# A change to a kernel

A Trainium2 kernel in raw Bass. Each change is traced through the code before it is run; then its result is given, and at the end why.

## The inputs

From the reference program:

~~~python
D_MODEL = 1024
BATCH = 1
SEQ = 512
DEPTH = 2
HEAD_DIM = 64
SB_HEADS = 4
MLA_HEADS = 4
RWKV_HEADS = 8
SB_WIDTH = SB_HEADS * HEAD_DIM
MLA_WIDTH = MLA_HEADS * HEAD_DIM
RWKV_WIDTH = RWKV_HEADS * HEAD_DIM
MIX_WIDTH = SB_WIDTH + MLA_WIDTH + RWKV_WIDTH
MLA_Q_LORA = 192
MLA_KV_LORA = 128
MLA_NOPE_DIM = 64
MLA_ROPE_DIM = 32
MLA_V_DIM = HEAD_DIM
ROPE_THETA = 10000.0
RWKV_DECAY_LORA = 64
RWKV_AAA_LORA = 64
RWKV_GATE_LORA = 128
RWKV_GN_EPS = 64e-5
SB_COLS = 3 * SB_WIDTH
MLA_COLS = MLA_Q_LORA + MLA_KV_LORA + MLA_ROPE_DIM
RWKV_COLS = 3 * RWKV_WIDTH + RWKV_DECAY_LORA + RWKV_AAA_LORA + RWKV_GATE_LORA
IN_COLS = SB_COLS + MLA_COLS + RWKV_COLS
D_FF = 2816
CONV_WIDTH = 3
Q_BLOCK = 128
LN_EPS = 1e-5
RMS_EPS = 1e-6
DEEPNORM_ALPHA = (2 * DEPTH) ** 0.25
DEEPNORM_BETA = (8 * DEPTH) ** -0.25
N_MIXERS = 2
N_LAYERS_A = (DEPTH + N_MIXERS - 1) // N_MIXERS
N_LAYERS_B = DEPTH // N_MIXERS
LRU_WIDTH = D_MODEL
LRU_HEADS = 4
CONV_WIDTH_2 = 4
LRU_C = 8.0
def setup_inputs(seed=0):
    out = dict(first_inputs(seed))
    for name, value in second_inputs(seed + 1).items():
        if name != "x":
            out[name + "_2"] = value
    return out
def setup_inputs(seed=0):
    import zlib
    import numpy as np
    out = dict(_drawn_inputs(seed))
    spreads = {}
    factors = {'mla_q_norm': 8.0,
     'mla_kv_norm': 8.0,
     'rwkv_w2': 8.0,
     'rwkv_a0': 7.211,
     'rwkv_k_k': 5.611,
     'rwkv_k_a': 4.78,
     'rwkv_gn_g': 8.0,
     'rwkv_gn_b': 8.0,
     'ffn_conv_b': 8.0,
     'norm_mix_g_2': 3.414,
     'lru_b_y_2': 8.0,
     'lru_b_in_2': 5.911,
     'lru_conv_b_2': 5.516,
     'lru_b_a_2': 8.0,
     'lru_b_x_2': 8.0,
     'lru_b_out_2': 22.199,
     'norm_ffn_g_2': 3.641,
     'pool_scale_2': 4.137}
    for name, (base, spread) in spreads.items():
        noise = np.random.default_rng([zlib.crc32(name.encode()), seed]).standard_normal(out[name].shape)
        drawn = base * np.exp(spread * noise) if base else spread * noise
        out[name] = __import__('jax').numpy.asarray(drawn.astype(out[name].dtype))
    for name, factor in factors.items():
        out[name] = (out[name] * factor).astype(out[name].dtype)
    return out
~~~

## The kernel

This version passes the check below. Parts that the changes do not touch are left out, as marked.

~~~python
from contextlib import ExitStack, contextmanager
import numpy as np
import concourse.bass as bass
from concourse import mybir
F32 = mybir.dt.float32
F32R = mybir.dt.float32r
I32 = mybir.dt.int32
ALU = mybir.AluOpType
ACT = mybir.ActivationFunctionType
AX_X = mybir.AxisListType.X
P = 128
S = 512
D = 1024
KT = D // P
# ... lines 15 to 32 left out
C_WO = 26
C_FFN = []
_s = C_WO + KT
# ... lines 36 to 40 left out
C_Y, C_IN, C_AX, C_OUT, C_F0 = 0, 8, 16, 20, 28
# ... lines 42 to 49 left out
class Place:
    def __init__(self, pair0, use0, special):
        self.pair0, self.use0, self.special = pair0, use0, special
    def chunk(self, s, i=0):
        return self.pair0 * 2 + s + i * 2
    def landed(self, s, i=0):
        return (self.pair0 + s // 2 + i + 1) * 16
    def use(self, s, i=0):
# ... lines 58 to 110 left out
class Chain:
# ... lines 112 to 116 left out
        wait = self.apart or type(self.eng).wait_ge
        wait(self.eng, self.sem, self.base + self.n)
    @contextmanager
    def loop(self, count, calls):
        base, n = self.base, self.n
        with self.eng.Fori(0, count) as i:
# ... lines 123 to 126 left out
def build(nc, x_in, stream, mod_stream, vecs1, vecs2, consts, out):
    ctx = ExitStack()
    with ctx:
# ... lines 130 to 159 left out
        norm_sum = at("norm_sum", [P, S], krv_at)
        norm_sq = at("norm_sq", [P, S], krv_at + 2048)
        sq = at("sq", [P, 2, S], krv_at + 4096)
# ... lines 163 to 250 left out
        dbank = [ctx.enter_context(nc.psum_tensor(f"dense{i}", [P, S], F32)) for i in range(2)]
        aux = [ctx.enter_context(nc.psum_tensor(f"aux{i}", [P, S], F32)) for i in range(6)]
# ... lines 253 to 268 left out
        pe_chunk = sem("pe_chunk")
# ... lines 270 to 275 left out
        dve_chain, act_chain, pool_chain = sem("dve_chain"), sem("act_chain"), sem("pool_chain")
        sq_ready, sums_tile, sums_pe = sem("sq_ready"), sem("sums_tile"), sem("sums_pe")
        var_ready, sd_ready, stat_ready, rows_pe = (sem("var_ready"), sem("sd_ready"),
                                                    sem("stat_ready"), sem("rows_pe"))
        n_mul, n_aff = sem("n_mul"), sem("n_aff")
# ... lines 281 to 341 left out
        def _(sp):
# ... lines 343 to 360 left out
            first = C_FFN[0][0]
            with sp.Fori(0, DEPTH) as layer:
                n0 = layer * LC + 2
                with sp.Fori(0, first // 2) as i:
# ... lines 365 to 367 left out
                with sp.Fori(0, MODS) as i:
                    for j in range(2):
                        load(n0 + first + i * 2 + j, j)
# ... lines 371 to 373 left out
                with sp.Fori(0, (LC - first) // 2 - MODS) as i:
                    for j in range(2):
                        load(n0 + first + 2 * MODS + i * 2 + j, j)
            with sp.Fori(0, LC2 // 2 - 1) as i:
# ... lines 378 to 384 left out
        def _(pe):
            def split_product(o, w, w_rows, k_rhs, first, last):
# ... lines 387 to 389 left out
                pe.matmul(o, a, h, start=first, stop=False)
                pe.matmul(o, a, l, start=False, stop=False)
                return pe.matmul(o, b, h, start=False, stop=last)
            def dense(pl, s, i, h, l, tiles=KT, tile_sem=None, tile_at=0, part=None):
                slot = s % 2
                pe.wait_ge(lo_done, pl.chunk(s, i) + 1)
# ... lines 396 to 401 left out
                if k == tiles - 1:
                    m.then_inc(pe_chunk, 1)
            def section(pl, s, count, h, l, tiles=KT, tile_sem=None, tile_at=0, extra=None,
                        late=None, part=None):
                for j in range(2):
                    dense(pl, s + j, 0, h, l, tiles, tile_sem if j == 0 else None, tile_at, part)
                    if late:
                        late(j)
                if count > 2:
                    with pe.Fori(1, count // 2) as i:
                        for j in range(2):
                            dense(pl, s + j, i, h, l, tiles)
                            if extra:
# ... lines 415 to 426 stand in the diff
                    for t in range(BLOCKS):
                        m = pe.matmul(aux[4 + n][:, t * P:(t + 1) * P],
                                      stat[:, 2 + n, t:t + 1].to_broadcast([P, P]),
                                      const("ident"), start=True, stop=True)
                m.then_inc(rows_pe, 1)
            def latent(L, pl):
                pe.wait_ge(in_landed, 32)
                pe.wait_ge(csq_ready, L + 1)
                pe.matmul(aux[0][:], const("ones"), csq[:, 0, :], start=True, stop=False)
                pe.matmul(aux[0][:], const("ones", slice(0, 64)), csq[0:64, 1, :],
                          start=False, stop=True)
                pe.matmul(aux[1][:], const("ones"), csq[:, 2, :], start=True, stop=True)\
                  .then_inc(c_ms, 1)
# ... lines 440 to 444 left out
                pe.wait_ge(lo_done, pl.chunk(C_UP + 1) + 1)
# ... lines 446 to 468 left out
                m.then_inc(pe_chunk, 2)
            def attention(L, pl):
# ... lines 471 to 508 left out
                def lora(n):
                    if n == 0:
                        pe.wait_ge(lo_done, pl.chunk(C_LORA) + 1)
                        pe.wait_ge(ll_ready, L * 2 + 2)
                    if n < 2:
                        pe.wait_ge(bank_free[n], pl.use(C_WO + n))
# ... lines 515 to 519 left out
                    split_product(dbank[n % 2][:], (slot, col), r, (xh[r, t, :], xl[r, t, :]),
                                  True, True).then_inc(lora_pe if n < 11 else pe_chunk, 1)
# ... lines 522 to 556 left out
            def recurrence_block(B, b, half):
# ... lines 558 to 561 left out
                for n, src in enumerate((Bh, K, V)):
                    for p in range(4):
                        m = pe.transpose(aux[n][:, p * P:(p + 1) * P], src[:, p, :],
# ... lines 565 to 608 left out
                for h in range(8):
                    pe.matmul(aux[0][:, h * 64:(h + 1) * 64], nT[:, 4 * (h % 2) + h // 2, :],
                              tV[:, h * 64:(h + 1) * 64], start=(h == 0), stop=False,
                              skip_group_check=True)
                for c in range(2):
# ... lines 614 to 616 left out
                    for p in range(4):
                        m = pe.matmul(aux[0][rows, p * P:(p + 1) * P], A[:, p, rows],
                                      s_in[:, p, :], start=False, stop=(p == 3),
                                      skip_group_check=True)
                    m.then_inc(u0_pe, 1)
                    for p in range(4):
                        cols = slice(p * P, (p + 1) * P)
                        pe.matmul(aux[2][:, cols], tK[rows, cols], tV[rows, cols],
                                  start=(p == 0), stop=False, skip_group_check=True)
# ... lines 626 to 633 left out
                    for p in range(4):
                        cols = slice(p * P, (p + 1) * P)
                        m = pe.matmul(aux[2][:, cols], tB[rows, cols], uu[rows, cols],
                                      start=False, stop=(p == 3), skip_group_check=True)
                    m.then_inc(s_pe, 1)
                for p in range(4):
# ... lines 640 to 642 left out
                    pe.matmul(o, uu[:, cols], lbT[:, p:p + 5:4, :], start=(p % 2 == 0),
                              stop=False, skip_group_check=True)
                    pe.matmul(o, tV[:, cols], lkT[:, p:p + 5:4, :], start=False, stop=False,
                              skip_group_check=True)
                    for c in range(2):
                        t = slice(64 * c, 64 * c + 64)
                        m = pe.matmul(o[:, :, t], st[:, (2 * half + c) % 4, p, :],
                                      R_now[:, p, t].unsqueeze(1).to_broadcast([P, 2, 64]),
                                      start=False, stop=(p % 2 == 1 and c == 1),
                                      skip_group_check=True)
                    if p % 2:
                        m.then_inc(y_pe, 1)
            def group_norm(L, pl):
                for q in range(2):
# ... lines 657 to 661 left out
                    dense(pl, C_WO + q, 0, xh, xl, part=range(4))
# ... lines 663 to 668 left out
            with pe.Fori(0, DEPTH) as L:
# ... lines 670 to 675 left out
                with pe.Fori(0, 2) as i:
# ... lines 677 to 679 left out
                section(pl, C_WO, KT, xh, xl, tile_sem=mixl_ready, tile_at=L * 8,
# ... lines 681 to 690 left out
                for g, tiles in enumerate(GROUPS1):
                    up, down = C_FFN[g]
# ... lines 693 to 695 left out
                    late = section(pl, down, KT, hidh, hidl, tiles, tile_sem=hidl_ready,
# ... lines 697 to 703 left out
            for h in range(4):
                pe.wait_ge(lo_done, pl.chunk(C_AX + h) + 1)
# ... lines 706 to 713 left out
                m.then_inc(pe_chunk, 1)
            section(pl, C_OUT, KT, xh, xl, tile_sem=xl_ready, tile_at=48)
            norm_sums(5, 6)
            H1 = H0 + 8
            def ffn2(c0, xl_at, hid_at):
                section(pl, c0, 8, xh, xl, tile_sem=xl_ready, tile_at=xl_at)
                section(pl, c0 + 8, 8, hidh, hidl, tile_sem=hidl_ready, tile_at=hid_at)
                with pe.Fori(1, GROUPS2) as g:
                    pg = Place(pl.pair0 + g * 8, [pl.use0[0] + g * 8, pl.use0[1] + g * 8],
                               pl.special)
                    with pe.Fori(0, 4) as i:
                        for j in range(2):
                            dense(pg, c0 + j, i, xh, xl)
                    for j in range(2):
                        dense(pg, c0 + 8 + j, 0, hidh, hidl, 8,
                              hidl_ready if j == 0 else None, hid_at + g * 8)
                    with pe.Fori(1, 4) as i:
                        for j in range(2):
                            dense(pg, c0 + 8 + j, i, hidh, hidl)
            ffn2(C_F0, 56, H1)
            norm_sums(6, 7)
            for c in range(2):
                pe.wait_ge(lo_done, pl.chunk(C_POOL + c) + 1)
# ... lines 737 to 744 left out
                m.then_inc(pe_chunk, 1)
            norm_sums(7, 8)
            ffn2(C_F1, 72, H1 + 32)
            norm_sums(8, 9)
        @block.scalar
        def _(act):
            chain = Chain(act, act_chain)
            def prepare(pl, s, i=0, lead=False):
                slot = s % 2
                act.wait_ge(w_landed[slot], pl.landed(s, i))
                if not lead:
                    act.wait_ge(pe_chunk, pl.chunk(s, i) - 1)
                act.activation(wh[:, slot].rearrange("p k m -> p (k m)"), raw[:, slot, :],
                               ACT.Copy).then_inc(hi_done, 1)
            def done(pl, s, i=0, more=True):
                if more:
# ... lines 761 to 770 stand in the diff
            def split_hi(dst, src):
                act.activation(dst, src, ACT.Copy).then_inc(xh_ready, 1)
            def layer_norm(k, g, b, then=None):
                norm_stats(k)
                for m in range(KT):
                    act.wait_ge(n_mul, 8 * k + m + 1)
                    act.activation(x[:, m, :], nt[:, m % 2, :], ACT.Identity,
                                   scale=vec(g, m), bias=vec(b, m)).then_inc(n_aff, 1)
# ... lines 779 to 787 stand in the diff
                if m in (0, 3):
                    prepare(place1(0), m % 2, 0, True)
            act.wait_ge(in_landed, 32)
            act.activation(cond[:], pv2[:, V2["c"]:V2["c"] + 8], ACT.Sigmoid)\
               .then_inc(cond_sig, 1)
            lam = pv2[:, V2["lam"]:V2["lam"] + 8]
            chain(act.activation(small[:, 0, :], lam, ACT.Abs))
            chain(act.activation(small[:, 0, :], small[:, 0, :], ACT.Exp, scale=-1.0))
            act.activation(small[:, 1, :], small[:, 0, :], ACT.Ln, bias=1.0).then_inc(lam_a, 1)
            def projections(L, pl):
                act.wait_ge(vecs_ready, L + 1)
                def keep_own(s, i, dst, col):
                    done(pl, s, i)
                    act.activation(dst, dbank[s % 2][:], ACT.Copy,
                                   scale=one_minus[:, bass.ds(col, 1)]).then_inc(shift_a, 1)
                for j in range(2):
                    keep_own(C_WAG + j, 0, wag[:, j, :], j)
                with act.Fori(0, 6) as i:
# ... lines 806 to 812 stand in the diff
                    done(pl, s)
                    act.activation(dst, dbank[s % 2][:], ACT.Copy)\
                       .then_inc(bank_free[s % 2], 1)
            def latent(L, pl):
                for s in (C_UP - 1, C_UP - 2):
                    act.wait_ge(bank_free[s % 2], pl.use(s) + 1)
                act.activation(csq[:, 0, :], cq[:, 0, :], ACT.Square)
                act.activation(csq[0:64, 1, :], cq[0:64, 1, :], ACT.Square)
                act.activation(csq[:, 2, :], ckv[:], ACT.Square).then_inc(csq_ready, 1)
                act.wait_ge(c_var, L + 1)
                act.activation(crs[:], crs[:], ACT.Ln).then_inc(c_sd, 1)
                act.wait_ge(c_sd, L * 2 + 1)
                act.activation(crs[:], crs[:], ACT.Exp, scale=-0.5).then_inc(c_sd, 1)
                act.wait_ge(vtok_pe, L + 1)
# ... lines 827 to 829 left out
                for n, (dst, src) in enumerate(((xh[:, 4, :], cq[:, 0, :]),
# ... lines 831 to 833 left out
                    act.activation(dst, src, ACT.Copy).then_inc(ch_ready, 1)
# ... lines 835 to 842 left out
                for s in (C_UP, C_UP + 1):
                    done(pl, s)
# ... lines 845 to 847 left out
            def attention(L, pl):
# ... lines 849 to 881 left out
                def lora_out(n):
                    p, src = n // 3, dbank[n % 2][:]
                    if n < 11:
                        act.wait_ge(lora_pe, L * 11 + n + 1)
                    else:
                        act.wait_ge(pe_chunk, pl.chunk(C_LORA) + 1)
                    if n % 3 == 0:
                        if p >= 2:
                            act.wait_ge(cum_ready, L * 4 + p - 1)
                        a = act.activation(decay[:, p % 2, :], src, ACT.Sigmoid,
                                           bias=vec("w0", p))
                    elif n % 3 == 1:
                        a = act.activation(aa[:, p, :], src, ACT.Sigmoid, bias=vec("a0", p))
                    else:
                        a = act.activation(gg[:, p, :], src, ACT.Copy)
                    a.then_inc(lora_read, 1)
                weights(0)
                for u in range(NU):
# ... lines 900 to 910 left out
                    if u == LORA_AT[-1] + 2:
                        done(pl, C_LORA)
# ... lines 913 to 926 left out
            def recurrence_block(B, b, last):
# ... lines 928 to 938 left out
                if not last:
# ... lines 940 to 944 left out
                if not last:
                    stage_block(b + 1, "A")
                for q in range(2):
                    act.wait_ge(y_pe, B * 2 + q + 1)
                    for g in range(2):
                        r = slice(64 * g, 64 * g + 64)
                        src = aux[3 + q][r, :].rearrange("q (p g t) -> q p g t", p=2, g=2)
                        a = act.activation(yy[r, 2 * q:2 * q + 2, bass.ts(b, P)],
                                           src[:, :, g, :], ACT.Copy)
                    a.then_inc(y_read, 1)
            def group_norm(L):
                for q in range(2):
                    for r in range(2):
                        k = L * 4 + 2 * q + r + 1
                        act.wait_ge(yc_ready, k)
                        act.activation(ysq[:, r, :], yc[:, r, :], ACT.Square)\
# ... lines 961 to 982 left out
            with act.Fori(0, DEPTH) as L:
                pl = place1(L)
                projections(L, pl)
                latent(L, pl)
                attention(L, pl)
                recurrence_inputs(L, pl)
                act.wait_ge(khat_ready, L + 1)
                act.wait_ge(rhat_ready, L + 1)
                stage_block(0, "KRV", False)
                act.wait_ge(bhat_ready, L + 1)
                stage_block(0, "B")
                act.wait_ge(hats_ready, L + 1)
                stage_block(0, "A")
                with act.Fori(0, BLOCKS - 1) as b:
# ... lines 997 to 1006 stand in the diff
                    with act.Fori(0, tiles) as i:
                        t = L * 22 + 8 * g + i
                        done(pl, up, i)
                        act.wait_ge(ua_zero, L + 1)
                        act.wait_ge(conv_done, t)
                        act.activation(ua[:, 2:S + 2], dbank[0][:], ACT.Copy)\
                           .then_inc(bank_free[0], 1)
                        act.wait_ge(conv_done, t + 1)
                        act.activation(gel[:], cv[:], ACT.Gelu, bias=vec("conv_b", 8 * g + i))\
# ... lines 1016 to 1026 stand in the diff
            act.wait_ge(n_aff, 32)
            def modulated(k, scale, bias, hi=True):
                act.wait_ge(fold_ready, 1)
                norm_stats(k)
                for m in range(KT):
                    act.wait_ge(n_mul, 8 * k + m + 1)
                    act.activation(nt[:, m % 2, :], nt[:, m % 2, :], ACT.Identity,
                                   scale=scale(m), bias=bias(m)).then_inc(n_aff, 1)
                    if hi:
                        act.wait_ge(n_aff, 8 * k + m + 1)
                        split_hi(xh[:, m, :], nt[:, m % 2, :])
            modulated(4, lambda m: small[:, 4, m:m + 1], lambda m: mod[:, 0, m:m + 1])
            with act.Fori(0, 4) as i:
                for j in range(2):
                    m = i * 2 + j
                    done(pl, C_Y + j, i)
                    act.activation(gate[:, m, :], dbank[j][:], ACT.Gelu_apprx_tanh,
                                   bias=vec2("b_y", m)).then_inc(bank_free[j], 1)
            with act.Fori(0, 4) as i:
                for j in range(2):
                    m = i * 2 + j
                    done(pl, C_IN + j, i)
# ... lines 1049 to 1054 left out
            def gates(h):
                done(pl, C_AX + h)
# ... lines 1057 to 1074 left out
                for t in range(2):
                    act.wait_ge(a_ready, 2 * h + t + 1)
                    act.wait_ge(m2_ready, 2 * h)
                    act.activation(nt[:, t, :], ga[:, o + t, :], ACT.Square)\
                       .then_inc(a2_ready, 1)
            def roots(h):
                o = 2 * (h % 2)
                for t in range(2):
                    act.wait_ge(m2_ready, 2 * h + t + 1)
                    act.activation(tb[o + t], tb[o + t], ACT.Sqrt).then_inc(m_ready, 1)
                for t in range(2):
                    act.wait_ge(h_ready, 2 * h + t + 1)
                    split_hi(xh[:, 2 * h + t, :], xc[:, 2 * h + t, :])
            gates(0)
            for h in range(1, 4):
                gates(h)
                roots(h - 1)
            roots(3)
            def gated_add(s, i, m, j, scale, bias, k):
# ... lines 1094 to 1107 stand in the diff
                def group(pg, h0, stats, end):
                    with act.Fori(0, 4) as i:
                        for j in range(2):
                            done(pg, c0 + j, i)
                            t = h0 + i * 2 + j
                            act.wait_ge(hf_ready, t)
                            act.activation(gel[:], dbank[j][:], ACT.Relu)\
                               .then_inc(bank_free[j], 1)
                            hidden_hi(hf_ready, t + 1, i * 2 + j, j)
                    def down(i, more):
# ... lines 1118 to 1127 stand in the diff
                g = GROUPS2 - 1
                group(Place(pl.pair0 + g * 8, [u + g * 8 for u in pl.use0], pl.special),
                      hid0 + g * 8, True, last)
            ffn2(C_F0, 5, 0, 0, False)
            norm_stats(6)
            def modulate(m):
                act.wait_ge(n_mul, 8 * 6 + m + 1)
                act.activation(nt[:, m % 2, :], nt[:, m % 2, :], ACT.Identity,
                               scale=small[:, 9, m:m + 1], bias=mod[:, 1, m:m + 1])\
                   .then_inc(n_aff, 1)
            modulate(0)
            for m in range(KT):
                if m + 1 < KT:
                    modulate(m + 1)
                act.wait_ge(pooled_ready, m + 1)
                split_hi(xh[:, m, :], hp[:, m % 2, :])
            for c in range(2):
                done(pl, C_POOL + c)
                for o in range(4):
                    m = 4 * c + o
                    if m >= 2:
                        act.wait_ge(y_add, 8 + m - 1)
# ... lines 1150 to 1157 stand in the diff
                act.wait_ge(n_mul, 8 * 8 + m + 1)
                act.activation(x[:, m, :], nt[:, m % 2, :], ACT.Copy,
                               scale=vec2("final_g", m)).then_inc(out_tile, 1)
        @block.vector
        def _(dve):
            chain = Chain(dve, dve_chain)
            tt, stt, ts = dve.tensor_tensor, dve.scalar_tensor_tensor, dve.tensor_scalar
            MUL, ADD, SUB = ALU.mult, ALU.add, ALU.subtract
            def prepare(n, slot):
                dve.wait_ge(hi_done, n + 1)
                tt(wl[:, slot].rearrange("p k m -> p (k m)"), raw[:, slot, :],
                   wh[:, slot].rearrange("p k m -> p (k m)").bitcast(F32), SUB)\
                    .then_inc(lo_done, 1)
            def done(pl, s, i=0, more=True):
                n = pl.chunk(s, i)
# ... lines 1173 to 1178 stand in the diff
                dve.wait_ge(sums_pe, k + 1)
                mean, ex2, var, inv = stat[:, 0, 0:4], stat[:, 0, 4:8], stat[:, 1, 0:4], \
                    stat[:, 2, 0:4]
                if centred:
                    chain(ts(stat[:, 0, :], aux[4][:, 0:8], 1.0 / D, None, MUL))
                    chain(stt(var, mean, -1.0, mean, MUL, MUL))
                    chain(tt(var, var, ex2, ADD))
                    ts(inv, var, 0.0, eps, ALU.max, ADD).then_inc(var_ready, 1)
                else:
                    ts(inv, aux[4][:, 4:8], 1.0 / D, eps, MUL, ADD).then_inc(var_ready, 1)
                dve.wait_ge(sd_ready, k + 1)
                if centred:
                    chain(dve.reciprocal(inv, inv))
                    stt(stat[:, 3, 0:4], mean, -1.0, inv, MUL, MUL).then_inc(stat_ready, 1)
# ... lines 1193 to 1195 left out
            def normal(m, centred):
                if centred:
                    chain(tt(nt[:, m % 2, :], x[:, m, :], aux[4][:], MUL))
                    tt(nt[:, m % 2, :], nt[:, m % 2, :], aux[5][:], ADD).then_inc(n_mul, 1)
                else:
                    tt(nt[:, m % 2, :], x[:, m, :], aux[4][:], MUL).then_inc(n_mul, 1)
            def norm_tiles(centred, xh_at, source):
                normal(0, centred)
                for m in range(KT):
                    if m + 1 < KT:
                        if m and not centred:
                            dve.wait_ge(xl_ready, xh_at + m)
                        normal(m + 1, centred)
                    dve.wait_ge(xh_ready, xh_at + m + 1)
                    low(xl[:, m, :], source(m), xh[:, m, :], xl_ready)
            for m in range(KT):
                dve.wait_ge(xh_ready, m + 1)
                low(xl[:, m, :], x[:, m, :], xh[:, m, :], xl_ready)
                if m in (0, 3):
                    prepare(m % 2, m % 2)
# ... lines 1216 to 1224 left out
            def projections(L, pl):
                dve.wait_ge(vecs_ready, L + 1)
                def add_previous(s, i, dst, col, k):
                    prepare(pl.chunk(s, i) + 2, s % 2)
# ... lines 1229 to 1234 left out
                with dve.Fori(0, 6) as i:
# ... lines 1236 to 1238 left out
                for s in range(C_SB, C_UP):
                    prepare(pl.chunk(s) + 2, s % 2)
# ... lines 1241 to 1244 left out
            def latent(L, pl):
# ... lines 1246 to 1259 left out
                for n, (r, t, src) in enumerate(((slice(0, P), 4, cq[:, 0, :]),
# ... lines 1261 to 1263 left out
                    low(xl[r, t, :], src, xh[r, t, :], cl_ready)
# ... lines 1265 to 1270 left out
                for s in (C_UP, C_UP + 1):
                    prepare(pl.chunk(s) + 2, s % 2)
            def attention(L, pl):
# ... lines 1274 to 1308 left out
                for u in range(NU):
# ... lines 1310 to 1328 left out
                    if u == LORA_AT[-1] + 3:
                        prepare(pl.chunk(C_LORA) + 2, C_LORA % 2)
# ... lines 1331 to 1350 left out
            def recurrence_block(B, half):
                def turn(dst, src, hs):
                    return dve.transpose(dst[:, hs, :].rearrange("p h t -> p (h t)"),
                                         src[:, hs, :].rearrange("p h t -> p (h t)"))
# ... lines 1355 to 1394 left out
            def group_norm(L):
                for q in range(2):
# ... lines 1397 to 1404 left out
                        dve.wait_ge(gv_pe, L * 4 + 2 * q + r + 1)
                        ts(ysq[:, r, :], aux[2 + r][:], 1.0 / HD, GN_EPS, MUL, ADD)\
                            .then_inc(gvar_ready, 1)
                    for r in range(2):
                        dve.wait_ge(gsd_ready, L * 6 + 3 * q + 3)
                        tt(yc[:, r, :], yc[:, r, :], ysq[:, r, :], MUL).then_inc(gn_mul, 1)
                    for r in range(2):
                        p = 2 * q + r
                        dve.wait_ge(gn_aff, L * 4 + p + 1)
                        chain(tt(yc[:, r, :], yc[:, r, :], bv[:, p, :], ADD))
                        tt(yc[:, r, :], yc[:, r, :], gg[:, p, :], MUL).then_inc(yf_ready, 1)
                    for r in range(2):
                        p = 2 * q + r
# ... lines 1418 to 1423 stand in the diff
                else:
                    tt(x[:, m, :], x[:, m, :], dbank[s % 2][:], ADD)\
                        .then_inc(bank_free[s % 2], 1)
            with chain.loop(DEPTH, PER["layer"]) as L:
                pl = place1(L)
                projections(L, pl)
                latent(L, pl)
                attention(L, pl)
                recurrence_inputs(L, pl)
                with dve.Fori(0, 2) as i:
                    for half in range(2):
                        recurrence_block(L * 4 + i * 2 + half, half)
# ... lines 1436 to 1443 stand in the diff
                    up, down = C_FFN[g]
                    def mod_times_cond(off, i, j):
                        if g == 2:
                            return
                        pairs = L * MODS + (g * MODS + off) // 2 + i
                        dve.wait_ge(mod_landed[j], (pairs + 1) * 16)
                        tt(mraw[:, j], mraw[:, j], cond[:].unsqueeze(2)
                           .to_broadcast([P, KT, P]), MUL).then_inc(mod_mul, 1)
                    with chain.loop(tiles, 2) as i:
                        t = L * 22 + 8 * g + i
                        mod_times_cond(0, i, 0)
                        done(pl, up, i)
                        dve.wait_ge(bank_free[0], pl.use(up, i) + 1)
                        dve.wait_ge(gel_ready, t)
                        m = i + 8 * g
                        chain(ts(cv[:], ua[:, 2:S + 2], vec("conv2", m), None, MUL))
                        chain(stt(cv[:], ua[:, 1:S + 1], vec("conv1", m), cv[:], MUL, ADD))
                        stt(cv[:], ua[:, 0:S], vec("conv0", m), cv[:], MUL, ADD)\
                            .then_inc(conv_done, 1)
                        mod_times_cond(0, i, 1)
                        done(pl, up + 1, i)
                        dve.wait_ge(gel_ready, t + 1)
                        tt(hf[:, 0, :], gel[:], dbank[1][:], MUL).then_inc(bank_free[1], 1)
                        dve.wait_ge(hidh_ready, t + 1)
                        low(hidl[:, i, :], hf[:, 0, :], hidh[:, i, :], hidl_ready)
# ... lines 1469 to 1476 stand in the diff
                norm_scale(L * 2 + 1, True, LN_EPS)
                norm_tiles(True, L * 16 + 16, lambda m: x[:, m, :])
            pl = PLACE2
            H0 = DEPTH * 22
            dve.wait_ge(mod_out, DEPTH)
            def fold(dst, l, at, gain):
                return stt(small[:, dst, :], mod[:, l, at:at + 8], 1.0, gain, ADD, MUL)
            def gain(name, l):
                return pv2[:, V2[name] + 8 * l:V2[name] + 8 * l + 8]
            fold(4, 0, 8, gain("mix_g", 0))
            fold(5, 0, 32, gain("ffn_g", 0))
            fold(9, 1, 8, gain("mix_g", 1))
            fold(10, 1, 32, gain("ffn_g", 1))
# ... lines 1490 to 1494 left out
            with dve.Fori(0, 4) as i:
                for j in range(2):
                    done(pl, C_Y + j, i)
            with chain.loop(4, 6) as i:
                for j in range(2):
                    m = i * 2 + j
                    done(pl, C_IN + j, i)
# ... lines 1502 to 1512 left out
            def one_minus_a2(h):
                done(pl, C_AX + h)
# ... lines 1515 to 1523 left out
                    dve.wait_ge(gx_ready, m + 1)
                    chain(tt(gx[:, o, :], gx[:, o, :], tb[o], MUL))
                    chain(dve.tensor_tensor_scan(xc[:, m, :], ga[:, o, :], gx[:, o, :], 0.0,
                                                 MUL, ADD))
                    tt(xc[:, m, :], xc[:, m, :], gate[:, m, :], MUL).then_inc(h_ready, 1)
                for t in range(2):
                    m = 2 * h + t
                    dve.wait_ge(xh_ready, 48 + m + 1)
                    low(xl[:, m, :], xc[:, m, :], xh[:, m, :], xl_ready)
            one_minus_a2(0)
            for h in range(1, 4):
                one_minus_a2(h)
                scan(h - 1)
            scan(3)
# ... lines 1538 to 1546 stand in the diff
                def group(pg, h0, end):
                    with dve.Fori(0, 4) as i:
                        for j in range(2):
                            t = h0 + i * 2 + j
                            done(pg, c0 + j, i)
                            dve.wait_ge(bank_free[j], pg.use(c0 + j, i) + 1)
                            tt(hf[:, j, :], gel[:], gel[:], MUL).then_inc(hf_ready, 1)
                            dve.wait_ge(hidh_ready, t + hidh0 + 1)
                            low(hidl[:, i * 2 + j, :], hf[:, j, :], hidh[:, i * 2 + j, :],
                                hidl_ready)
# ... lines 1557 to 1565 stand in the diff
                with dve.Fori(0, GROUPS2 - 1) as g:
                    group(Place(pl.pair0 + g * 8, [pl.use0[0] + g * 8, pl.use0[1] + g * 8],
                                pl.special), hid0 + g * 8, False)
                g = GROUPS2 - 1
                group(Place(pl.pair0 + g * 8, [u + g * 8 for u in pl.use0], pl.special),
                      hid0 + g * 8, last)
            ffn2(C_F0, 5, 0, 56, 0, H0 + 8, False)
            norm_scale(6, False, RMS_EPS)
            chain(dve.memset(cs[:, :, 0:16], 0.0))
            normal(0, False)
            def pooled(m):
                dve.wait_ge(window_ready, m + 1)
                stt(hp[:, m % 2, :], hp[:, m % 2, :], 1.0 / POOL_WINDOWS[m // 2],
                    nt[:, m % 2, :], MUL, SUB).then_inc(pooled_ready, 1)
# ... lines 1580 to 1595 left out
            for c in range(2):
                done(pl, C_POOL + c)
# ... lines 1598 to 1603 left out
            for m in range(KT):
                if m >= 2:
                    dve.wait_ge(out_tile, m - 1)
                normal(m, False)
        @block.gpsimd
        def _(pool):
            chain = Chain(pool, pool_chain, wait_apart)
            for n, s in enumerate((mod_red, mod_red, sums_tile, sums_tile)):
                pool.memset(small[:, 14, n:n + 1], 0.0).then_inc(s, 1)
            pool.wait_ge(in_landed, 32)
            def clear_sums(k, ready, value, centred=False):
                pool.wait_ge(sums_pe, k)
                wait_apart(pool, ready, value)
                if centred:
# ... lines 1618 to 1632 stand in the diff
                chain(pool.tensor_copy(pv[:], pv_next[:]))
                pool.tensor_scalar(one_minus[:, 0:14], pv[:, V1["mu"]:V1["mu"] + 14], -1.0, 1.0,
                                   ALU.mult, ALU.add)
                pool.tensor_scalar(one_minus[:, 14:18], pv[:, V1["k_a"]:V1["k_a"] + 4], -1.0, 1.0,
                                   ALU.mult, ALU.add).then_inc(vecs_ready, 1)
                wait_apart(pool, krot_ready, L + 1)
                for h in range(4):
                    t = pool.tensor_copy(kh[64:96, h, :], krot[64:96, :])
                t.then_inc(kh_rope, 1)
                pool.wait_ge(up_dve, L * 4 + 4)
                pool.wait_ge(up_act, L * 8 + 8)
                wait_apart(pool, kh_rope, L + 1)
                for p in range(4):
                    pool.tensor_scalar(kk[:, p, :], krv[:, p, :], vec("k_k", p), None, ALU.mult)
                pool.wait_ge(cum_ready, L * 4 + 4)
                wait_apart(pool, lora_read, L * 12 + 12)
                for p in range(4):
# ... lines 1650 to 1652 left out
                    chain(pool.tensor_scalar(b, aa[:, p, :], vec("k_a", p),
                                             one_minus[:, 14 + p:15 + p], ALU.mult, ALU.add))
# ... lines 1655 to 1682 left out
                with pool.Fori(1, BLOCKS) as b:
# ... lines 1684 to 1690 left out
                with chain.loop(MODS, 4) as i:
                    for j in range(2):
# ... lines 1693 to 1695 left out
                        chain(pool.tensor_tensor(w[:, 0:4], w[:, 0:4], w[:, 4:8], ALU.add))
                        chain(pool.tensor_tensor(w[:, 0:2], w[:, 0:2], w[:, 2:4], ALU.add))
                        pool.wait_ge(mod_pe, m)
                        pool.tensor_tensor(mred[:, j, :], w[:, 0], w[:, 1], ALU.add)\
# ... lines 1700 to 1702 left out
                clear_sums(L * 2 + 2, sums_pe, L * 2 + 2)
# ... lines 1704 to 1742 left out
def weight_stream(a):
    out = np.zeros((CHUNKS, P, CHUNK), np.float32)
    R0 = 768 + 352
    for l in range(DEPTH):
# ... lines 1747 to 1773 left out
        for m in range(KT):
            o[C_WO + m] = chunk_of(a["w_o"][l], slice(m * P, (m + 1) * P))
        up_w, down_w = a["ffn_w_up"][l], a["ffn_w_down"][l]
        for g, n in enumerate(GROUPS1):
            up, down = C_FFN[g]
# ... lines 1779 to 1782 left out
            for m in range(KT):
                o[down + m] = chunk_of(down_w, slice(m * P, (m + 1) * P), 8 * g * P, n)
    o = out[DEPTH * LC:]
    for m in range(KT):
# ... lines 1787 to 1789 left out
        o[C_OUT + m] = chunk_of(a["lru_w_out_2"][0], c)
    def square(w):
        return w.reshape(2, P, 2, P).transpose(1, 2, 0, 3).reshape(P, 512)
    for h in range(4):
        o[C_AX + h] = np.concatenate([square(a[n][0, h]) for n in ("lru_w_a_2", "lru_w_x_2")], 1)
    for c in range(2):
        o[C_POOL + c] = np.concatenate([square(a["pool_w_2"][0, 2 * c + g]) for g in range(2)], 1)
    for l, c0 in enumerate((C_F0, C_F1)):
        w1, w2 = a["ffn_w1_2"][l], a["ffn_w2_2"][l]
        for g in range(GROUPS2):
            for t in range(8):
                f = (8 * g + t) * P
                o[c0 + 16 * g + t] = chunk_of(w1, slice(f, f + P))
                o[c0 + 16 * g + 8 + t] = chunk_of(w2, slice(t * P, (t + 1) * P), 8 * g * P)
# ... lines 1804 to 1853 left out
~~~

## The check

Each version is built for the chip and then run in the instruction-level simulator with its race detector on. The run must end, and the outputs must be finite and agree with the reference within bounds. A version can fail by a data race, a semaphore race, a deadlock, NaN or inf, wrong values, a read of memory that it has not written, or a refusal by the build. The simulator fills memory that was never written with NaN and refuses most reads of bytes that still belong to an earlier tile.

## Change 1, to the kernel above

~~~diff
--- before.py
+++ after.py
@@ -415,12 +415,20 @@
                                 extra(i - 1, j)
                 return (lambda j: extra(count // 2 - 1, j)) if extra else None
             def norm_sums(k, s, centred=False):
-                pe.wait_ge(sums_tile, 8 * s + 10)
-                for n, src in ((0, norm_sum), (1, norm_sq))[0 if centred else 1:]:
+                parts = ((0, norm_sum[:], x[:, KT - 1, :]),
+                         (1, norm_sq[:], sq[:, 1, :]))[0 if centred else 1:]
+                def add(n, src, first, last):
                     for t in range(BLOCKS):
                         m = pe.matmul(aux[4][:, 4 * n + t:4 * n + t + 1],
                                       src[:, t * P:(t + 1) * P], const("ones", n=1),
-                                      start=True, stop=True)
+                                      start=first and t == 0, stop=last, skip_group_check=True)
+                    return m
+                pe.wait_ge(sums_tile, 7 * s + 9)
+                for n, most, _ in parts:
+                    add(n, most, n == parts[0][0], False)
+                pe.wait_ge(sq_ready, 8 * s + 8)
+                for n, _, tail in parts:
+                    m = add(n, tail, False, True)
                 m.then_inc(sums_pe, 1)
                 pe.wait_ge(stat_ready, k + 1)
                 for n in range(2 if centred else 1):
@@ -761,10 +769,15 @@
                     prepare(pl, s + 2, i)
                 else:
                     act.wait_ge(pe_chunk, pl.chunk(s, i) + 1)
-            def squares(pl, k, s, m, i=0, j=0):
+            def square(k, m, summed):
+                if m == 1:
+                    act.wait_ge(sums_pe, summed)
+                else:
+                    act.wait_ge(sums_tile, 7 * k + max(m + 1, 2))
+                act.activation(sq[:, m % 2, :], x[:, m, :], ACT.Square).then_inc(sq_ready, 1)
+            def squares(pl, k, s, m, i, summed):
                 act.wait_ge(bank_free[s % 2], pl.use(s, i) + 1)
-                act.wait_ge(sums_tile, 8 * k + m + 1)
-                act.activation(sq[:, j, :], x[:, m, :], ACT.Square).then_inc(sq_ready, 1)
+                square(k, m, summed)
             def norm_stats(k):
                 act.wait_ge(var_ready, k + 1)
                 act.activation(stat[:, 2, 0:4], stat[:, 2, 0:4], ACT.Sqrt).then_inc(sd_ready, 1)
@@ -779,9 +792,7 @@
                     act.wait_ge(n_aff, 8 * k + m + 1)
                     split_hi(xh[:, m, :], x[:, m, :])
                     if then is not None:
-                        act.wait_ge(sums_tile, 8 * then + m + 1)
-                        act.activation(sq[:, m % 2, :], x[:, m, :], ACT.Square)\
-                           .then_inc(sq_ready, 1)
+                        square(then, m, k + 1)
             for m in range(KT):
                 act.wait_ge(x_landed[m // 2], 16)
                 split_hi(xh[:, m, :], x[:, m, :])
@@ -806,7 +817,7 @@
                     for j in range(2):
                         keep_own(C_KRV + j, i, krv[:, i * 2 + j, :], i * 2 + j + 2)
                 act.wait_ge(n_aff, L * 16)
-                act.wait_ge(sums_tile, L * 24 + 2)
+                act.wait_ge(sums_tile, L * 21 + 2)
                 for s, dst in zip(range(C_SB, C_UP), (sbq[:, 0, :], sbq[:, 1, :], sbk[:, 0, :],
                                                       sbk[:, 1, :], sbvT[:, 0, :], sbvT[:, 1, :],
                                                       cq[:, 0, :], cq[:, 1, :], ckv[:])):
@@ -997,10 +1008,10 @@
                     recurrence_block(L * 4 + b, b, False)
                 recurrence_block(L * 4 + BLOCKS - 1, BLOCKS - 1, True)
                 group_norm(L)
-                with act.Fori(0, KT // 2) as i:
+                for i in range(KT // 2):
                     for j in range(2):
                         done(pl, C_WO + j, i)
-                        squares(pl, L * 3, C_WO + j, i * 2 + j, i, j)
+                        squares(pl, L * 3, C_WO + j, i * 2 + j, i, L * 2)
                 layer_norm(L * 2, "ln1_g", "ln1_b")
                 for g, tiles in enumerate(GROUPS1):
                     up, down = C_FFN[g]
@@ -1016,11 +1027,11 @@
                            .then_inc(gel_ready, 1)
                         done(pl, up + 1, i)
                         hidden_hi(bank_free[1], pl.use(up + 1, i) + 1, i, 0)
-                    with act.Fori(0, KT // 2) as i:
+                    for i in range(KT // 2):
                         for j in range(2):
                             done(pl, down + j, i)
                             if g == 2:
-                                squares(pl, L * 3 + 1, down + j, i * 2 + j, i, j)
+                                squares(pl, L * 3 + 1, down + j, i * 2 + j, i, L * 2 + 1)
                 layer_norm(L * 2 + 1, "ln2_g", "ln2_b", L * 3 + 2)
             pl = PLACE2
             H0 = DEPTH * 22
@@ -1094,14 +1105,13 @@
                 done(pl, s, i)
                 act.activation(nt[:, j, :], dbank[j][:], ACT.Identity, scale=scale(m),
                                bias=bias(m)).then_inc(bank_free[j], 1)
-            with act.Fori(0, 4) as i:
+            for i in range(4):
                 for j in range(2):
                     m = i * 2 + j
                     gated_add(C_OUT + j, i, m, j, lambda m: mod[:, 0, bass.ds(16 + m, 1)],
                               lambda m: small[:, 8, bass.ds(m, 1)], 5)
                     act.wait_ge(y_add, m + 1)
-                    act.wait_ge(sums_tile, 8 * 6 + m + 1)
-                    act.activation(sq[:, j, :], x[:, m, :], ACT.Square).then_inc(sq_ready, 1)
+                    square(6, m, 5)
             def ffn2(c0, k, lay, hid0, last):
                 modulated(k, lambda m: small[:, 5 if lay == 0 else 10, m:m + 1],
                           lambda m: mod[:, lay, 24 + m:25 + m])
@@ -1118,10 +1128,10 @@
                         for j in range(2):
                             done(pg, c0 + 8 + j, i, more)
                             if stats:
-                                squares(pg, k + 2, c0 + 8 + j, i * 2 + j, i, j)
-                    with act.Fori(0, 3) as i:
-                        down(i, True)
-                    down(3, not end)
+                                squares(pg, k + 2, c0 + 8 + j, i * 2 + j, i,
+                                        k + 1)
+                    for i in range(4):
+                        down(i, not end or i < 3)
                 with act.Fori(0, GROUPS2 - 1) as g:
                     group(Place(pl.pair0 + g * 8, [pl.use0[0] + g * 8, pl.use0[1] + g * 8],
                                 pl.special), hid0 + g * 8, False, False)
@@ -1150,8 +1160,7 @@
                     act.activation(nt[:, o % 2, :], aux[o][:], ACT.Copy,
                                    scale=small[:, 11, m:m + 1]).then_inc(ax_read, 1)
                     act.wait_ge(y_add, 8 + m + 1)
-                    act.wait_ge(sums_tile, 8 * 8 + m + 1)
-                    act.activation(sq[:, o % 2, :], x[:, m, :], ACT.Square).then_inc(sq_ready, 1)
+                    square(8, m, 7)
             ffn2(C_F1, 7, 1, 32, True)
             norm_stats(8)
             for m in range(KT):
@@ -1173,6 +1182,9 @@
                 if more:
                     prepare(n + 2, s % 2)
                 dve.wait_ge(pe_chunk, n + 1)
+            def refill(pl, s, i=0, more=True):
+                if more:
+                    prepare(pl.chunk(s, i) + 2, s % 2)
             def low(dst, src, hi, ready):
                 tt(dst, src, hi.bitcast(F32), SUB).then_inc(ready, 1)
             def norm_scale(k, centred, eps):
@@ -1418,6 +1430,7 @@
                         dve.wait_ge(mixh_ready, L * 8 + 4 + p + 1)
                         low(xl[:, 4 + p, :], yc[:, r, :], xh[:, 4 + p, :], mixl_ready)
             def residual(pl, s, i, m, alpha):
+                dve.wait_ge(pe_chunk, pl.chunk(s, i) + 1)
                 if alpha:
                     stt(x[:, m, :], x[:, m, :], ALPHA, dbank[s % 2][:], MUL, ADD)\
                         .then_inc(bank_free[s % 2], 1)
@@ -1436,8 +1449,8 @@
                 group_norm(L)
                 with dve.Fori(0, 4) as i:
                     for j in range(2):
-                        done(pl, C_WO + j, i)
                         residual(pl, C_WO + j, i, i * 2 + j, True)
+                        refill(pl, C_WO + j, i)
                 norm_scale(L * 2, True, LN_EPS)
                 norm_tiles(True, L * 16 + 8, lambda m: x[:, m, :])
                 for g, tiles in enumerate(GROUPS1):
@@ -1469,8 +1482,8 @@
                     with dve.Fori(0, 4) as i:
                         for j in range(2):
                             mod_times_cond(16, i, j)
-                            done(pl, down + j, i)
                             residual(pl, down + j, i, i * 2 + j, g == 0)
+                            refill(pl, down + j, i)
                 dve.wait_ge(mod_pe, (L + 1) * 2 * MODS)
                 tt(mod[:, bass.ds(L, 1), :].rearrange("p l c -> p (l c)"), aux[0][:, 0:48],
                    pv2[:, bass.ds(V2["b_mod"] + L * 48, 48)], ADD).then_inc(mod_out, 1)
@@ -1538,9 +1551,9 @@
             with dve.Fori(0, 4) as i:
                 for j in range(2):
                     m = i * 2 + j
-                    done(pl, C_OUT + j, i)
                     dve.wait_ge(bank_free[j], pl.use(C_OUT + j, i) + 1)
                     tt(x[:, m, :], x[:, m, :], nt[:, j, :], ADD).then_inc(y_add, 1)
+                    refill(pl, C_OUT + j, i)
             def ffn2(c0, k, lay, xh_at, hid0, hidh0, last):
                 norm_scale(k, False, RMS_EPS)
                 norm_tiles(False, xh_at, lambda m: nt[:, m % 2, :])
@@ -1557,9 +1570,10 @@
                     def down(i, more):
                         for j in range(2):
                             m = i * 2 + j
-                            done(pg, c0 + 8 + j, i, more)
+                            dve.wait_ge(pe_chunk, pg.chunk(c0 + 8 + j, i) + 1)
                             stt(x[:, m, :], dbank[j][:], mod[:, lay, bass.ds(40 + m, 1)],
                                 x[:, m, :], MUL, ADD).then_inc(bank_free[j], 1)
+                            refill(pg, c0 + 8 + j, i, more)
                     with dve.Fori(0, 3) as i:
                         down(i, True)
                     down(3, not end)
@@ -1618,15 +1632,13 @@
                     pool.memset(norm_sum[:], 0.0)
                 chain(pool.memset(norm_sq[:], 0.0))
             def sum_tiles(s, centred=False):
-                with pool.Fori(0, 4) as i:
-                    for j in range(2):
-                        m = i * 2 + j
-                        pool.wait_ge(sq_ready, 8 * s + m + 1)
-                        pool.wait_ge(sums_tile, 8 * s + m + 2)
-                        if centred:
-                            pool.tensor_tensor(norm_sum[:], norm_sum[:], x[:, m, :], ALU.add)
-                        pool.tensor_tensor(norm_sq[:], norm_sq[:], sq[:, j, :], ALU.add)\
-                            .then_inc(sums_tile, 1)
+                for m in range(KT - 1):
+                    pool.wait_ge(sq_ready, 8 * s + m + 1)
+                    pool.wait_ge(sums_tile, 7 * s + m + 2)
+                    if centred:
+                        pool.tensor_tensor(norm_sum[:], norm_sum[:], x[:, m, :], ALU.add)
+                    pool.tensor_tensor(norm_sq[:], norm_sq[:], sq[:, m % 2, :], ALU.add)\
+                        .then_inc(sums_tile, 1)
             with chain.loop(DEPTH, PER["pool"]) as L:
                 pool.wait_ge(vecs_landed, 16 * (L + 1))
                 wait_apart(pool, n_aff, L * 16)
~~~

### Trace

1. Hunks in order.
- `norm_sums`: first pass over `norm_sum`/`norm_sq` after `sums_tile >= 7s+9`, tail pass over `x[:,7]`/`sq[:,1]` after `sq_ready >= 8s+8`. Writes columns 0..7 of `aux[4]`.
- ACT `square`/`squares`: waits on `sums_pe` (m = 1) or `sums_tile`, writes `sq[:, m % 2]`.
- `layer_norm`: `square(then, m, k + 1)`.
- `projections`: `sums_tile` constant 24L becomes 21L.
- ACT `C_WO`, `down`, `C_OUT` and `ffn2` squares: loops unrolled, new call; pool-mixer squares: new call.
- DVE `refill`: weight preparation after the residual. `residual` waits on `pe_chunk` itself.
- Pool `sum_tiles`: seven tiles, unrolled, seven increments.

2. `sums_tile` counts. Two increments come from the initial memset loop, seven per group. Group s starts at 7s+2 and tile m leaves 7s+m+3. The last summed tile, m=6, gives 7s+9, which is the PE wait. Pool's wait before tile m is 7s+m+2: 2 for s=0,m=0, 5 for m=3, 8 for m=6. The projections wait at L=1 is 23 = 2+3·7, groups 0 to 2 complete. The counts close.

3. Is `sq` overwritten early? For m=0 ACT waits 7k+2, so all seven sums of the previous group are done. For m=3 it waits 7k+4, tile 1 done. For m=7 it waits 7k+8, tile 5 done. For m=1 the earlier user of `sq[:,1]` is the PE tail read of the previous group, followed by `sums_pe`. `summed` is 2L for group 3L, 2L+1 for group 3L+1, 2L+2 for 3L+2, then 5, 6, 7, 8 for groups 6, 7, 8, 9. The norm numbers k = 4, 5, 6, 7 raise `sums_pe` to exactly 5 to 8. Group 2 has no norm in layer 0 (the unaltered k and s numbering skips it); its `sq[:,1]` tile 7 has no reader, and pool's tile 5 read was awaited by square m=7. This closes.

4. Does the accumulation give right sums? Centred: `add(0, norm_sum, True, False)` uses start at t=0 only, clearing the written bits of the whole bank of `aux[4]`. By the Trainium skill's PSUM page, later matmuls without the flag overwrite columns whose bit is clear and set it. Columns 1..3 and 4..7 are overwritten, and the tail pass adds to all eight. Non-centred: `parts` holds only n=1, `parts[0][0]` is 1, so start falls on column 4. The group keeps one start, and the values are right.

5. Who writes the tail operands? `sq[:,1]` holds tile 7 once `sq_ready` is 8s+8; for s=5 that is 48, all six groups' squares. For centred groups 0, 1, 3, 4 the same square was awaited by `bank_free` after DVE's residual of `x[:,7]`. The ACT rewrite of `x` follows the statistics and hence `sums_pe`. Both close.

6. Does `refill` after the residual make a cycle? `residual` for chunk n waits `pe_chunk >= n+1`. Dense n needs `lo_done` n+1, given by the refill two chunks earlier. Refill n+2 needs `hi_done` n+3, which ACT gives after `pe_chunk >= n+1`, before it waits for `bank_free`. In `C_OUT`, DVE waits for `bank_free` from `gated_add`, whose `done` prepares first on ACT without needing this DVE refill. No cycle, and `wl` is overwritten only after dense n through `hi_done`. The final `down(3, not end)` skips it on both engines: ACT uses `not end or i < 3`.

7. Is `aux[4]` free when the first pass writes it? Before the change PE waited for eight summed tiles; now it waits for seven. The earlier readers of `aux[4]` are DVE's `normal(m)`. For groups produced by residuals (0, 1, 3, 4, 6, 7, 9) the squares depend on DVE's residual or `y_add`, which comes after all earlier `normal` calls on DVE. For group 8, `square(8, ...)` follows `y_add`, also after norm 6. Those close.

8. Group 5 is different: its squares are taken inside `layer_norm(L * 2 + 1, "ln2_g", "ln2_b", L * 3 + 2)` at L=1, k=3, while DVE is still running `norm_tiles` from `aux[4]` and `aux[5]`. ACT trip m=6: `wait n_mul >= 8*3+7 = 31`, affine, `n_aff` 31, `split_hi` of tile 6, `square(5, 6, 4)` with `sums_tile >= 42`, `sq_ready` reaches 47. Pool tile 6: `sq_ready >= 47`, `sums_tile >= 43`, add, increment to 44. PE `norm_sums(4, 5)`: `sums_tile >= 7*5+9 = 44`, then matmuls into `aux[4][:, 4:8]`, the first with start.

9. Where is DVE then? In trip m=6 it issues `normal(7, True)`, whose first operation is `tt(nt[:, 1, :], x[:, 7, :], aux[4][:], MUL)`; its completion leads to `n_mul` 32. The chain of step 8 needs only `n_mul` 31, from `normal(6)`. Trip m=5 of DVE has `low(5)` between the two, and nothing in ACT, pool or PE on that chain waits for DVE after `normal(6)`.

10. Could another wait order it? The tail wait `sq_ready >= 48` does imply `n_mul >= 32`, because ACT's m=7 trip waits for it; but it stands after the first pass. Before the change pool's eighth sum needed `sq_ready` 48, so the old wait of 50 covered `normal(7)`. PE's own earlier waits are `stat_ready` and the rows product of norm 3, both before `normal(0)`. The call line for `norm_sums(4, 5)` is among lines left out; norm 4 must follow group 5's sums and precede `C_Y`, whose operand comes from norm 4. A wait on `n_mul` or `xl_ready` there is not shown, and the diff adds none.

11. Effect: PE may write the bank of `aux[4]` while DVE reads it across all 512 columns for tile 7. The Trainium skill's PSUM page treats a TensorE write and a VectorE read of one bank and quadrant at once as a collision, so the pair needs a semaphore order. In likely timing, ACT's three operations plus a pool add outlast DVE's `low(5)` and `normal(7)`, so values may come out right; the race detector still has an unordered write and read.

12. Other places briefly. `skip_group_check=True` is a keyword already in use on matmuls. The tail operands `x[:, 7, :]` and `sq[:, 1, :]` are SBUF slices of the same partition count; dtypes are set in lines partly left out. Unrolled Python indices suit `bass.ds` with plain integers. Nothing here fails earlier.

13. Weighing: counts, written bits, `sq` reuse and refill order all close. The one fault is the early first pass of `norm_sums(4, 5)` into `aux[4]`, unordered with DVE's `normal(7)` of norm 3. The forecast is a data race, subject only to an unseen wait in the left-out PE lines.

Verdict before the run: it fails with a data race (chance of passing: 13 in 100).

### Result

The version failed with a data race.

~~~text
PsumBankConflict: PSUM bank conflict (core 0): PE WRITE(aux4) and the earlier DVE READ(aux4) both use PSUM bank 6, partitions 0-31, and nothing orders them: the earlier instruction is DVE instruction #1373 and engine PE is only synchronized with DVE instructions through #1371.
Prior Instruction I-9010 : DVE TensorTensor out=[dt.float32@nt_68_set+512:[[1024, 128], [1, 512]]] in=[dt.float32@x_49_set+3584:[[4096, 128], [1, 512]], dt.float32@aux4_set:[[512, 128], [1, 512]]] op=AluOpType.mult  update:S[dve_chain]++1
Current Instruction I-3098 :  PE Matmult wait:S[sums_tile]>=44 out=[dt.float32@aux4_set+4:[[512, 128], [1, 1]]] in=[dt.float32@cst_55_set+768:[[3520, 128], [1, 1]], dt.float32@norm_sq_66_set:[[512, 128], [1, 128]]] start_tensor_calc=True stop_tensor_calc=False tile_size=(128, 128) tile_position=(0, 0) 
~~~

## Trying a fix

Steps 8 to 11 found this fault: PE waits for `sums_tile` >= 44 and writes `aux4` columns 4 to 7 while `normal(7, True)` of norm 3 reads the bank. DVE is ordered only through #1371; the read is #1373. PE needs `n_mul` >= 32, which is `8 * k` at k=4.

~~~diff
--- before.py
+++ after.py
@@ -424,4 +424,6 @@
                                       start=first and t == 0, stop=last, skip_group_check=True)
                     return m
+                if not centred:
+                    pe.wait_ge(n_mul, 8 * k)
                 pe.wait_ge(sums_tile, 7 * s + 9)
                 for n, most, _ in parts:
~~~

Norms 0 to 3 raise `n_mul` to 32, the last increment following both DVE reads of `normal(7, True)`, so the first pass is ordered. The waits for k=5 to 8 ask for 40 to 64, all from finished norms. DVE needs no later PE work to reach 32, so no cycle forms; the old wait implied the same event. Centred calls stay ordered through the residuals. The remaining risk is a second fault in groups 6 to 9, which the first run did not reach. Chance of passing: 82 in 100.

The patched version passed the check.

The check passed, so the simulator finds the pair ordered and no later fault; the patched version was not run on a chip. The patch cures the fault. It gives up only group 5's chance to start the first pass before `normal(7, True)` has finished; the tail pass stays separate. For k=5 to 8 the wait adds no order that the residual or `y_add` path did not already give. The call that gives k = 4 with group 5 is among the left-out lines: the message's 44 confirms s = 5, and k = 4 is inferred from the order of the norms. The printed code shows no other place to mend.

## Why change 1 failed

The deciding rule is in the Trainium skill's PSUM page: a TensorE write and a VectorE read of one bank and quadrant need an order, whichever columns they touch.

Before the change, `norm_sums(4, 5)` waited for 8·5+10 = 50 in `sums_tile`. That needed the eighth sum, hence ACT's square of tile 7, which follows its wait for `normal(7, True)`. A chip could be harmed if the accesses overlap, by a collision or by columns overwritten before the read (not run).

The trace in hindsight. The forecast was right. Steps 8 to 10 decided it, with the pair, tile and wait value that the message prints.

Step 5 has one false phrase: "the same square was awaited by `bank_free`". The code is the reverse: `squares` waits for `bank_free[s % 2]`, then squares. Its conclusion stands, since the square still follows the residual.

Step 7 names only `normal(m)` as an earlier reader of `aux[4]`. That is incomplete: `norm_scale` reads its first eight columns, and ACT's `recurrence_block` copies from `aux[3 + q]`, which is `aux[4]` for q = 1. Its conclusion for the residual groups stands, since `norm_scale` comes before `normal` on DVE and the ACT copies come before the squares on ACT.

Step 10 left open an unseen wait in the left-out call lines; the message settles that none orders this pair. Step 11's "values may come out right" is a timing guess, not run.

The patched version settles, for the simulator, the counts, `sq` reuse, accumulation and refill order closed in steps 2 to 6. No second fault was named.

To carry over. When a PE wait is lowered so that sums start before the last tile, check what the old count also implied: here the eighth tile's square was the only proof that DVE had finished reading the PSUM bank to be overwritten.
